# Transformer block with windowed, dilated and memory attention and feed-forward network

A Trainium2 kernel in Tile, and a series of changes to it. Each change is traced through the code, then its result is given.

The kernel projects each 128-token tile on TensorE with weights split into a high and a low F32R part, then runs memory, sliding-window and dilated attention, the output projection and a feed-forward network. `Attn.step` is a software pipeline: a block's transposes and `pv` are issued `d_t` and `d_pv` steps after its scores, with the maximum and the exponentials one and two steps after them if `masked`, and `post` follows `pv`, for `at` five steps after the block entered. `Slots` is a clock in Python: `defer` and `defer_t` postpone the issue of evacuations and stores by ticks, and `bank` empties all but the newest `bufs - 1` pending lists before it hands out a PSUM tile of tag `T`. Dilated results are collected in `OS` tiles of eight blocks, stored to the DRAM scratch `obs`, and read back by `load_b` for `combine`. The framework inserts semaphores for the dependencies it sees in program order, so the order in which the Python code issues reads and writes decides what each read sees.

## The inputs

The reference program's inputs, by name, type and shape:

~~~text
x_prompt: float32 [1, 2048, 1024]
x_sample: float32 [8, 8, 1024]
cache_swa_k: float32 [1, 8, 128, 2, 64]
cache_swa_v: float32 [1, 8, 128, 2, 64]
cache_dil_k: float32 [1, 8, 2048, 6, 64]
cache_dil_v: float32 [1, 8, 2048, 6, 64]
cache_mem_k: float32 [1, 8, 256, 4, 64]
cache_mem_v: float32 [1, 8, 256, 4, 64]
mem_prompt: float32 [1, 256, 1024]
g_pre_mix: float32 [1, 1024]
w_in: float32 [1, 1024, 2048]
sinks: float32 [1, 2, 3]
w_mem_kv: float32 [1, 1024, 512]
w_o: float32 [1, 1024, 1024]
g_post_mix: float32 [1, 1024]
g_pre_ffn: float32 [1, 1024]
w_gate: float32 [1, 1024, 2816]
w_up: float32 [1, 1024, 2816]
w_down: float32 [1, 2816, 1024]
g_post_ffn: float32 [1, 1024]
~~~

## The kernel

This version passes the check below. Parts that the changes do not touch are left out, as marked.

~~~python
import heapq
from contextlib import ExitStack
import numpy as np
import concourse.bass as bass
import concourse.tile as tile
from concourse import mybir
from concourse._compat import with_exitstack
from concourse.masks import make_identity
F32 = mybir.dt.float32
F32R = mybir.dt.float32r
BF16 = mybir.dt.bfloat16
AF = mybir.ActivationFunctionType
OP = mybir.AluOpType
AX = mybir.AxisListType
PSUM = bass.MemoryType.PSUM
DRAM = bass.MemoryType.DRAM
D, SEQ, NB, NS = 1024, 2048, 8, 8
NT = SEQ // 128
TOK = SEQ + NB * NS
KT = D // 128
FF = 2816
NF = FF // 128
EPS = 1e-6
BIG = 3.0e38
NEG = -1.0e30
PAT = (1, 4, 16)
NKA = 640
NKB = 1408
# ... lines 29 to 36 left out
def constants():
# ... lines 38 to 48 left out
    pos = np.concatenate([np.arange(SEQ), np.tile(8192 + np.arange(NS), NB)]).astype(np.float32)
# ... lines 50 to 67 left out
    return {"c_masks": masks, "c_cs": cs.reshape(TOK, 64), "c_sel6": np.tile(sel6, (2, 1)),
            "c_fold": np.tile(np.eye(48, dtype=np.float32), (2, 1)), "c_sel4": sel4, "c_sel2": sel2, "c_smask": sm}
@with_exitstack
def body(ctx, tc, a, o, upto=9, dbg=None):
# ... lines 72 to 74 left out
    cst = ctx.enter_context(tc.tile_pool(name="cst", bufs=1))
    dram = ctx.enter_context(tc.tile_pool(name="dram", bufs=1, space=DRAM))
    def scratch(name, shape, dt=F32):
        return dbg[name] if name in dbg else dram.tile(shape, dt, name=name)
# ... lines 79 to 88 left out
    uts = dram.tile([NT + 1, 128, 2, KT, 128], F32, name="uts")
    hts = dram.tile([128, KT, TOK], F32, name="hts")
    pdk, pdv = o["p_dil_k"], o["p_dil_v"]
    sdk, sdv = o["s_dil_k"], o["s_dil_v"]
    idn = cst.tile([128, 128], F32, name="idn")
    make_identity(nc, idn)
    mhalf = cst.tile([128, 1], F32, name="mhalf")
    nc.gpsimd.memset(mhalf, -0.5)
    cs = cst.tile([128, NT + 1, 2, 32], F32, name="cs")
    gpm = cst.tile([128, KT], F32, name="gpm")
    def xrows(t):
        return a["x_prompt"][t * 128:(t + 1) * 128, :] if t < NT else a["x_sample"]
    def rows(t):
        return 128 if t < NT else 64
    def rstd(pool, ss, m=128):
        v = pool.tile([128, 1], F32, name="rs_v", bufs=3)
        r = pool.tile([128, 1], F32, name="rs_r", bufs=3)
# ... lines 106 to 109 left out
        def __init__(self):
            self.now, self.due, self.n, self.pend, self.last_t = 0, [], 0, [], 0
        def defer(self, k, fn):
            self.n += 1
            heapq.heappush(self.due, (self.now + k, self.n, fn))
        def defer_t(self, steps):
            steps = list(steps)
            self.pend.append(steps)
            def one():
                if steps:
                    steps.pop(0)()
                    if steps:
                        self.defer(1, one)
            self.defer(1, one)
        def flush_t(self, keep=0):
            while len(self.pend) > keep:
                steps = self.pend.pop(0)
                while steps:
                    steps.pop(0)()
        def tick(self):
            self.now += 1
            while self.due and self.due[0][0] <= self.now:
                heapq.heappop(self.due)[2]()
        def flush(self):
            while self.due:
                self.tick()
    sl = Slots()
    def split_w(raw, hi, lo, g=None):
        if g is None:
            nc.scalar.activation(hi, raw, AF.Copy)
            nc.vector.tensor_sub(lo, raw, hi.bitcast(F32))
        else:
            nc.scalar.activation(hi, raw, AF.Copy, scale=g)
            nc.vector.scalar_tensor_tensor(lo, raw, g, hi.bitcast(F32), op0=OP.mult, op1=OP.subtract)
    def rotary(pool, ps, out, t, nh, m):
        w = nh * 64
        t1 = pool.tile([128, 384], F32, name="rt1", bufs=1)
        t2 = pool.tile([128, 384], F32, name="rt2", bufs=1)
# ... lines 148 to 152 left out
        dup = lambda v, s: v[:, :, s:s + 1, :].to_broadcast([m, nh, nd, 32])
        def mul(x, i):
            nc.vector.tensor_mul(x[:m, :w].rearrange("p (a b) -> p a b", b=32), z3, tb(i))
        def last():
# ... lines 157 to 159 left out
    def bank(ps, bufs=2):
        sl.flush_t(bufs - 1)
        sl.last_t = sl.now
        return ps.tile([128, 4, 128], F32, name="T", bufs=bufs)
    def transpose_half(src, dst, m, ps, h):
        pt = bank(ps)
        for j in range(4):
# ... lines 167 to 175 left out
    class Attn:
        def __init__(self, sb, ps, d_t, d_pv, nS, share, masked):
            self.ps = ps
            self.sb, self.d_t, self.d_pv, self.share, self.masked = sb, d_t, d_pv, share, masked
            self.S = [ps.tile([128, 256], F32, name=f"S{i}", bufs=1) for i in range(nS)]
            self.T = ps.tile([128, 256], F32, name="PT", bufs=1)
            self.q, self.n, self.ns = [], 0, 0
        def step(self, b):
            q = self.q
            q.append(b)
            n = len(q) - 1
            def at(d):
                return q[n - d] if n >= d else None
            bt, bv = at(self.d_t), at(self.d_pv)
            bm, be = (at(1), at(2)) if self.masked else (b, b)
            if bt is not None:
                self.transposes(bt)
            if bv is not None:
                self.pv(bv)
                q[n - self.d_pv] = None
            if b is not None:
                if b.get("pre"):
                    b["pre"]()
                self.scores(b)
            if bm is not None:
                self.maximum(bm)
            if be is not None:
                self.exponentials(be)
            if bt is not None:
                self.evacuate(bt)
            if bv is not None and bv["post"]:
                bv["post"]()
# ... lines 208 to 213 left out
        def maximum(self, b):
            b["P"] = P = self.sb.tile([128, 256], F32, name="P", bufs=self.d_t + (not self.masked))[:, :b["nk"]]
# ... lines 216 to 219 left out
        def exponentials(self, b):
            src, scale = (b["P"], -1.0) if self.masked else (b["S"], 1.0)
            nc.scalar.activation(b["P"], src, AF.Exp, bias=b["nm"], scale=scale)
        def transposes(self, b):
            nk = b["nk"]
            pt = self.T
            if self.masked and self.n % 2 and sl.now >= sl.last_t + 3 and not any(sl.pend):
                pt = self.ps.tile([128, 4, 128], F32, name="T", bufs=1).rearrange("p a b -> p (a b)")
            b["T"] = pt = pt[:, :nk]
            for j in range(0, nk, 128):
                nc.tensor.transpose(pt[:, j:j + 128], b["P"][:, j:j + 128], idn)
            self.n += 1
            b["act"] = self.n % self.share[1] < self.share[0]
        def evacuate(self, b):
            PT = b["PT"] = self.sb.tile([128, 256], F32, name="PTs", bufs=self.d_pv - self.d_t + 1)[:, :b["nk"]]
# ... lines 235 to 244 left out
    def stack_q(pt, qt):
        return [lambda: nc.scalar.activation(qt, pt, AF.Copy, scale=0.125),
                lambda: nc.vector.scalar_tensor_tensor(qt[64:128], pt[64:128], 0.125, qt[64:128].bitcast(F32),
                                                       op0=OP.mult, op1=OP.subtract)]
    s1 = tc.alloc_tile_pool(name="s1", bufs=2)
    w1 = tc.alloc_tile_pool(name="w1", bufs=1)
    st0 = tc.alloc_tile_pool(name="st0", bufs=1, side="right")
    ps1 = tc.alloc_tile_pool(name="ps1", bufs=2, space=PSUM)
    W1h = w1.tile([128, KT, NKB], F32R, name="W1h")
    W1l = w1.tile([128, KT, NKB], F32R, name="W1l")
    XT, UT, ZX = {}, {}, {}
    def load_x(t, pool=s1):
        x = XT[t] = pool.tile([128, D], F32, name="x", bufs=2 if pool is s1 else 1)
        nc.sync.dma_start(x[:rows(t)], xrows(t))
    w_in_v = a["w_in"].rearrange("(k p) c -> p k c", p=128)
    w_mem_v = a["w_mem_kv"].rearrange("(k p) c -> p k c", p=128)
    GB = [(640, 384, 0), (1024, 384, 384), (1408, 384, 768), (1792, 256, 1152)]
    def prep_norm(t, junk=None):
        x, m = XT[t], rows(t)
        if t not in UT and junk is None:
            UT[t] = s1.tile([128, 2, KT, 128], F32R, name="uT", bufs=2)
        junk = UT[t][:, 0].rearrange("p k m -> p (k m)") if junk is None else junk
        ss = s1.tile([128, 1], F32, name="ss", bufs=3)
        nc.scalar.activation(junk[:m], x[:m], AF.Square, accum_out=ss[:m])
        r = rstd(s1, ss[:m], m)
        sl.defer(3, lambda: nc.vector.tensor_scalar(x[:m], x[:m], r[:m], None, op0=OP.mult))
    def prep_T(t, h):
        if t not in UT:
            UT[t] = s1.tile([128, 2, KT, 128], F32R, name="uT", bufs=2)
        ut, m = UT[t], rows(t)
        transpose_half(XT[t], ut, m, ps1, h)
        if h == 1:
            sl.defer(3, lambda: nc.sync.dma_start(uts[t, :, :, :, :m], ut[:, :, :, :m].bitcast(F32)))
    def group1(t, g):
        c0, n, h0 = GB[g]
        m, ut = rows(t), UT[t]
        z = ps1.tile([128, 512], F32, name="z", bufs=3)[:m, :n]
# ... lines 282 to 297 left out
        if g < 2:
            zr = s1.tile([128, 384], F32, name="zr", bufs=2)
# ... lines 300 to 303 left out
        elif g == 2:
            zr = s1.tile([128, 384], F32, name="zr", bufs=2)
            sl.defer(1, lambda: nc.scalar.activation(zr[:m, :n], z, AF.Copy))
            sl.defer(3, lambda: store(zr))
        else:
            zr = ZX[t] = s1.tile([128, 4, 2, 64], F32, name="zx", bufs=4)
# ... lines 310 to 313 left out
    KKx = s1.tile([128, 4, 256], F32R, name="KKx", bufs=1)
    KLx = s1.tile([128, 4, 256], F32R, name="KLx", bufs=1)
    MV = s1.tile([128, 2, 4, 66], F32, name="MV", bufs=1)
# ... lines 317 to 319 left out
    def mem_kv():
        raw = {}
        def ld(i):
            raw[i] = s1.tile([128, 256], F32, name="wraw", bufs=3)
            k, c = i // 2, 256 * (i % 2)
            nc.sync.dma_start(raw[i], w_mem_v[:, k, c:c + 256])
        def ldx(i):
            x = s1.tile([128, D], F32, name="xm", bufs=1)
# ... lines 328 to 333 left out
        Wmh = wap.tile([128, KT, NKA], F32R, name="wah")
        Wml = wap.tile([128, KT, NKA], F32R, name="wal")
        for i in range(16):
# ... lines 337 to 340 left out
            yield
            yield
        for i in range(2):
            mt = s1.tile([128, 2, KT, 128], F32R, name="um", bufs=1)
# ... lines 345 to 350 left out
            z = ps1.tile([128, 512], F32, name="z", bufs=3)
# ... lines 352 to 357 left out
            mk = s1.tile([128, 4, 2, 64], F32, name="mk", bufs=1)
            mv = s1.tile([128, 384], F32, name="zr", bufs=2)
# ... lines 360 to 369 left out
            c = slice(i * 128, (i + 1) * 128)
            sl.defer_t([lambda pt=pt, c=c: nc.scalar.activation(KKx[:, :, c], pt, AF.Copy),
                        lambda pt=pt, c=c: nc.vector.tensor_sub(KLx[:, :, c], pt, KKx[:, :, c].bitcast(F32))])
            for _ in range(3 - 3 * i):
                yield
    def x_blocks(t):
# ... lines 376 to 379 left out
        qt = s1.tile([128, 4, 128], F32R, name="qxT", bufs=2)
        sl.defer_t(stack_q(pt, qt))
        ob = {}
        nm = s1.tile([128, 4], F32, name="nmx", bufs=2)
        def blk(h):
            def out():
                if h == 0:
                    ob["O"] = ps1.tile([128, 4, 66], F32, name="O", bufs=1)
                return ob["O"][:, h, :]
            def post():
                O = ob["O"]
                r = s1.tile([128, 4, 1], F32, name="rx", bufs=2)
                nc.vector.reciprocal(r, O[:, :, 64:65])
                ox = s1.tile([128, 4, 64], F32, name="ox", bufs=1)
                nc.vector.tensor_mul(ox, O[:, :, 0:64], r.to_broadcast([128, 4, 64]))
                sl.defer(2, lambda: nc.sync.dma_start(cat[t * 128:(t + 1) * 128, 768:1024], ox.rearrange("p h e -> p (h e)")))
# ... lines 396 to 402 left out
    def load_w(g, kk):
        c0, n, h0 = GB[g]
        raw = RAW0[g, kk] = st0.tile([128, 2, 384], F32, name=f"raw{g % 2}{kk}", bufs=1)
        nc.sync.dma_start(raw[:, :, :n], w_in_v[:, kk:kk + 2, c0:c0 + n])
    def split1(g, kk):
        c0, n, h0 = GB[g]
        raw = RAW0.pop((g, kk))
        for j in range(2):
            split_w(raw[:, j, :n], W1h[:, kk + j, h0:h0 + n], W1l[:, kk + j, h0:h0 + n], gpm[:, kk + j:kk + j + 1])
        if g < 2:
            load_w(g + 2, kk)
    for g in range(2):
        for kk in range(0, KT, 2):
            load_w(g, kk)
        if g == 0:
            load_x(1)
            nc.sync.dma_start(cs[:, :NT].rearrange("p t s e -> p t (s e)"), a["c_cs"][:SEQ].rearrange("(t p) e -> p t e", p=128))
            nc.sync.dma_start(cs[:64, NT].rearrange("p s e -> p (s e)"), a["c_cs"][SEQ:])
            load_x(2, st0)
            UT[2] = st0.tile([128, 2, KT, 128], F32R, name="uT")
    prep_norm(0)
    sl.flush()
    split1(0, 0)
    prep_T(0, 0)
    sl.flush_t()
    split1(0, 2)
    prep_T(0, 1)
    sl.flush_t()
    split1(0, 4)
    prep_norm(1)
    split1(0, 6)
    mem = mem_kv()
    for g in range(4):
        for t in range(3):
            i = 0
            for _ in group1(t, g):
# ... lines 439 to 445 left out
                if g == 2 and t == 2 and i == 6:
                    prep_norm(3, st0.tile([128, 2, 384], F32, name="raw00", bufs=1).rearrange("p a b -> p (a b)").bitcast(BF16)[:, :D])
# ... lines 448 to 457 left out
    wap = tc.alloc_tile_pool(name="wA", bufs=1, side="right")
    WA, rawA = {}, {}
    def load_A(i):
        k, c = i // 3, 256 * (i % 3)
        n = min(256, NKA - c)
        rawA[i] = s1.tile([128, 256], F32, name="wraw", bufs=3)
        nc.sync.dma_start(rawA[i][:, :n], w_in_v[:, k, c:c + n])
    def split_A(i):
# ... lines 466 to 468 left out
        if i == 0:
            WA["h"] = wap.tile([128, KT, NKA], F32R, name="wah")
            WA["l"] = wap.tile([128, KT, NKA], F32R, name="wal")
        split_w(rawA.pop(i)[:, :n], WA["h"][:, k, c], WA["l"][:, k, c], gpm[:, k:k + 1])
    UA = {}
    def load_uT(t, pool):
        m = rows(t)
        UA[t] = pool.tile([128, 2, KT, 128], F32R, name="uT", bufs=2)
        nc.gpsimd.dma_start(UA[t][:, :, :, :m], uts[t, :, :, :, :m])
    mem_alive = True
    pend_x = [0, 1, 2]
    ia = 0
    for t in range(3, NT + 1):
        slot = 0
        for g in range(4):
            for _ in group1(t, g):
# ... lines 485 to 490 left out
                if slot == 1 and t + 1 <= NT:
                    prep_norm(t + 1)
                if slot in (10, 14) and t + 1 <= NT:
                    prep_T(t + 1, int(slot == 14))
                if slot == 20 and t + 2 <= NT:
                    load_x(t + 2)
                if t == NT and slot == 0:
                    load_uT(0, s1)
                if not mem_alive:
                    if (slot % 8 == 3 and len(xq) < 5 or len(pend_x) == 4) and len(pend_x) > (slot > 3):
                        x_blocks(pend_x.pop(0))
                    if slot % 8 == 6 or slot % 4 == 2 and len(xq) > 2:
                        at1.step(xq.pop(0) if xq else None)
                    if ia < 26 and slot % 8 == 0:
                        if ia >= 2:
# ... lines 506 to 515 left out
    s2a = tc.alloc_tile_pool(name="s2a", bufs=2, side="right", reuse_waits="tile")
    KKa = s2a.tile([128, 2, 4, 128], F32R, name="KKa", bufs=1)
    KLa = s2a.tile([128, 2, 4, 128], F32R, name="KLa", bufs=1)
    VA = s2a.tile([128, 4, 2, 66], F32, name="VA", bufs=1)
    PZ = dict(ps=ps1, z=ps1, nz=3, nT=2)
    Aq = []
    def a_dense(t, g, ZT):
        m, slot, ut = rows(t), t % 4, UA[t]
        z = PZ["z"].tile([128, 512], F32, name="z", bufs=PZ["nz"])
        c = slice(320 * g, 320 * g + 320)
# ... lines 526 to 529 left out
        if g == 0:
            ZT[t] = s2a.tile([128, 8, 2, 64], F32, name="za")
# ... lines 532 to 538 left out
        else:
            vt = s2a.tile([64, 2, 64], F32, name="vs", bufs=1)
# ... lines 541 to 555 left out
    QA = {}
    def a_transposes(t, i, ZT):
# ... lines 558 to 561 left out
        if i == 0:
            QA[t] = s2a.tile([128, 6, 128], F32R, name="qa")
            sl.defer_t(stack_q(pt, QA[t][:, 0:4]))
            sl.last_t += 1
            return
        q = stack_q(pt[:, 0:2], QA[t][:, 4:6])
        def k_hi():
            nc.scalar.activation(KKa[:, :, slot, :], pt[:, 2:4], AF.Copy)
        def k_lo():
            nc.vector.tensor_sub(KLa[:, :, slot, :], pt[:, 2:4], KKa[:, :, slot, :].bitcast(F32))
        sl.defer_t([q[0], k_hi, q[1], k_lo])
        sl.last_t += 3
        sl.defer(4, lambda: Aq.extend(a_blocks(t, QA.pop(t))))
    def a_gen():
        ZT = {}
        for t in range(NT + 1):
            for g in range(2):
                n = 0
                for _ in a_dense(t, g, ZT):
                    yield 1
                    n += 1
                    if t and n == 6:
                        while len(Aq) > 6 or sl.now < sl.last_t + 3:
                            yield 0
                        a_transposes(t - 1, g, ZT)
            if t + 2 <= NT:
                load_uT(t + 2, s2a)
    def a_blocks(t, qa):
        slot = t % 4
        nm = s2a.tile([128, 6], F32, name="nma", bufs=3)
        ob = {}
        def blk(h):
            kv = h // 3
            if t == 0:
                nk, ks, mask, vs = 128, slice(0, 1), masks[:, 128:256], [0]
            elif slot:
                nk, ks, mask, vs = 256, slice(slot - 1, slot + 1), masks[:, 0:256], [slot - 1, slot]
            else:
                nk, ks, mask, vs = 256, slice(0, 4, 3), masks[:, 128:384], [0, 3]
            def out():
                if h == 0:
                    ob["O"] = ps2.tile([128, 6, 66], F32, name="OA", bufs=1)
                return ob["O"][:, h, :]
            def post():
                O = ob["O"]
                e = s2a.tile([128, 6, 1], F32, name="ea", bufs=2)
                nc.vector.tensor_sub(e, nm[:, :, None], nsink[:, :, None])
                nc.scalar.activation(e, e, AF.Exp)
                nc.vector.tensor_add(e, O[:, :, 64:65], e)
                nc.vector.reciprocal(e, e)
                oa = s2a.tile([128, 6, 64], F32, name="oa", bufs=2)
                nc.vector.tensor_mul(oa, O[:, :, 0:64], e.to_broadcast([128, 6, 64]))
                sl.defer(1, lambda: nc.sync.dma_start(cat[t * 128:(t + 1) * 128, 0:384], oa.rearrange("p h e -> p (h e)")))
            return dict(nk=nk, oview=lambda x: x.rearrange("p (u j) -> p u j", j=128), q=qa[:, h, :],
                        k1=KKa[:, kv, ks, :], k2=KLa[:, kv, ks, :], mask=mask, init=nsink[:, h:h + 1], nm=nm[:, h:h + 1],
                        v=[VA[:, i, kv, :] for i in vs], out=out, post=post if h == 5 else None,
                        pre=sl.flush_t if h == 0 else None)
        return [blk(h) for h in range(6)]
    BH = {}
    def b_prep(h):
        st = BH[h] = {}
        c = slice(h * 64, h * 64 + 64)
        qv = qscr[:SEQ].rearrange("(t p) c -> p t c", p=128)
        kv = pdk.rearrange("(p t) c -> p t c", t=16)
        loaded = {}
        def load(what, i):
            n = loaded[what, i] = BP[0].tile([128, 8, 2, 64], F32, name="nat", bufs=3)
            src = (qv if what == "q" else kv)[:, 8 * i:8 * i + 8, c]
            for d in range(2):
                nc.sync.dma_start(n[:, :, d, :], src)
        def run(n):
            what, i = "kq"[n // 4], n % 4
            if n == 0:
                for nm in "QKL":
                    st[nm] = BP[h % 2].tile([128, 16, 128], F32R, name="B" + nm)
            s4 = slice(4 * i, 4 * i + 4)
            nat = loaded[what, i // 2]
            pt = bank(PZ["ps"], PZ["nT"])
            for j in range(4):
                nc.tensor.transpose(pt[:, j, :], nat[:, 4 * (i % 2) + j].rearrange("p d e -> p (d e)"), idn)
            if what == "q":
                sl.defer_t(stack_q(pt, st["Q"][:, s4]))
            else:
                sl.defer_t([lambda: nc.scalar.activation(st["K"][:, s4], pt, AF.Copy),
                            lambda: nc.vector.tensor_sub(st["L"][:, s4], pt, st["K"][:, s4].bitcast(F32))])
            if n == 1:
                load("q", 1)
        def loads():
            load("k", 0)
            load("k", 1)
            load("q", 0)
        return [loads] + [lambda n=n: run(n) for n in range(8)]
    def load_V(p, r):
        c = slice(p * 128, p * 128 + 128)
        dst = VB[r][:, :, 1:129]
        if r == 16:
            nc.sync.dma_start(dst, pdv.rearrange("(j c) e -> j c e", c=16)[:, :, c])
            return
        if r == 4:
            v = pdv.rearrange("(b j a c) e -> c b a j e", b=4, j=32, a=4, c=4)
        else:
            v = pdv.rearrange("(b j c) e -> b c j e", b=16, j=8, c=16)[None]
        for i in range(16):
            nc.sync.dma_start(dst[:, i, :], v[i // v.shape[1], i % v.shape[1], :, :, c])
    bn = [0]
    def b_blocks(h):
        st = BH[h]
        even = h % 2 == 0
        Q = st["Q"].rearrange("p t j -> p (t j)")
        os_ = {}
        def blk(pi, r, i):
# ... lines 673 to 695 left out
            if e == 0:
                os_["t"] = s2.tile([128, 8, 66], F32, name="OS", bufs=3)
            OS = os_["t"]
            n = bn[0]
            bn[0] += 1
            def store():
# ... lines 702 to 705 left out
                elif r == 4:
                    dst = obs[pi].rearrange("(b i c) h e -> i c b h e", b=4, c=4)[:, 2 * u:2 * u + 2, :, h, :]
                    for q in range(2):
                        nc.sync.dma_start(dst[:, q], OS[:, 4 * q:4 * q + 4])
                else:
                    e0 = e - 3 if h == 5 else 0
                    dst = obs[pi].rearrange("(b i) h e -> i b h e", i=128)[:, 8 * u + e0:8 * u + e + 1, h, :]
                    nc.sync.dma_start(dst, OS[:, e0:e + 1])
            def post():
                if n % 4 == 3:
                    nc.scalar.activation(OS[:, e - 3:e + 1, 0:65], OB[:, :, 0:65], AF.Copy)
                if e == 7 or e == 3 and r == 1 and h == 5:
                    sl.defer(1, store)
                if i == 15 and h in (1, 3):
                    load_V(h // 2 + 1, r)
            return dict(nk=nk, oview=oview, q=Q[:, qs], k1=keys(st["K"]), k2=keys(st["L"]),
                        mask=mask, init=BIG, nm=OS[:, e, 65:66],
                        v=[VB[r][:, x, 0:65] if even else VB[r][:, x, 65:130] for x in vs],
                        out=lambda: OB[:, n % 4, 0:65], post=post, pre=sl.flush_t if i == 0 else None)
        for pi, r in sorted(enumerate(PAT), reverse=(PAT[0] == 1) == (h == 5)):
            for i in range(16):
                yield blk(pi, r, i)
    WO, R = {}, {}
    def bcast(pool, name, src, m=128):
        g = pool.tile([128, D], F32, name=name, bufs=1)
        nc.sync.dma_start(g[:m], bass.AP(tensor=src.tensor, offset=src.offset, ap=[[0, m], [1, D]]))
        return g
    CT, BST, CTT, X3, HN = {}, {}, {}, {}, {}
    def load_a(t):
        c, r0 = R["s"].tile([128, 512], F32, name="ca", bufs=3), t * 128
# ... lines 736 to 738 left out
    def load_b(t):
        r0 = t * 128
        b = BST[t] = R["s"].tile([128, 3, 6, 66], F32, name="bst", bufs=2)
        nc.sync.dma_start(b.rearrange("p a h e -> p a (h e)"), obs[:, r0:r0 + 128].rearrange("a p h e -> p a (h e)"))
        c = CT[t, 1] = R["s"].tile([128, 512], F32, name="cb", bufs=2)
        nc.sync.dma_start(c[:, :128], cat[r0:r0 + 128, 896:])
    def load_x3(t):
        X3[t] = R["n"].tile([128, D], F32, name="x3")
        nc.sync.dma_start(X3[t], xrows(t))
    def combine(t):
        b, ct = BST.pop(t), CT[t, 1]
        nt = R["s"].tile([128, 6], F32, name="c_nt", bufs=2)
        w = R["s"].tile([128, 3, 6], F32, name="c_w", bufs=2)
        l = R["s"].tile([128, 3, 6], F32, name="c_l", bufs=2)
        den = R["s"].tile([128, 6], F32, name="c_d", bufs=2)
        nm = b[:, :, :, 65]
        def s0():
            nc.vector.tensor_tensor(nt, nm[:, 0], nm[:, 1], op=OP.min)
            nc.vector.tensor_tensor(nt, nt, nm[:, 2], op=OP.min)
            nc.vector.tensor_sub(w, nt[:, None, :].to_broadcast([128, 3, 6]), nm)
            nc.scalar.activation(w, w, AF.Exp)
        def s1():
            nc.vector.tensor_mul(l[:, :, 0::2], w[:, :, 0::2], b[:, :, 0::2, 0])
            nc.vector.tensor_mul(l[:, :, 1::2], w[:, :, 1::2], b[:, :, 1::2, 64])
            nc.vector.tensor_add(den, l[:, 0], l[:, 1])
            nc.vector.tensor_add(den, den, l[:, 2])
            nc.vector.reciprocal(den, den)
            nc.vector.tensor_mul(w, w, den[:, None, :].to_broadcast([128, 3, 6]))
        def ov(par):
            return b[:, :, par::2, 1:65] if par == 0 else b[:, :, par::2, 0:64]
        def mul(par, eng):
            wv = w[:, :, par::2, None].to_broadcast([128, 3, 3, 64])
            eng.tensor_mul(ov(par), ov(par), wv)
        def add(par):
            cv = ct[:, 128:].rearrange("p (h e) -> p h e", e=64)[:, par::2]
            nc.vector.tensor_add(cv, ov(par)[:, 0], ov(par)[:, 1])
            nc.vector.tensor_add(cv, cv, ov(par)[:, 2])
        return [s0, s1, lambda: mul(0, nc.gpsimd if t > 1 else nc.vector), lambda: mul(1, nc.vector), lambda: add(1), lambda: add(0)]
    def split_T(src, dst, m, pt):
        for j in range(4):
            nc.tensor.transpose(pt[:, j, :m], src[:m, j * 128:(j + 1) * 128], idn[:m, :m])
        return [lambda: nc.scalar.activation(dst[:, 0, :, :m], pt[:, :, :m], AF.Copy),
                lambda: nc.vector.tensor_sub(dst[:, 1, :, :m], pt[:, :, :m], dst[:, 0, :, :m].bitcast(F32))]
    def cat_T(t, i):
        CTT[t, i] = R["s"].tile([128, 2, 4, 128], F32R, name=f"ctT{i}", bufs=2)
        pt = bank(PZ["ps"], PZ["nT"])
        sl.defer_t(split_T(CT.pop((t, i)), CTT[t, i], 128, pt))
    HT3 = {}
    def h_half(src, dst, m, pt, h):
        for j in range(4):
            k = 4 * h + j
            nc.tensor.transpose(pt[:, j, :m], src[:m, k * 128:(k + 1) * 128], idn[:m, :m])
        return [lambda: nc.scalar.activation(dst[:, 4 * h:4 * h + 4, :m], pt[:, :, :m], AF.Copy)]
    def h_T(t, h):
        if h == 0:
            HT3[t] = R["n"].tile([128, KT, 128], F32, name="hT3")
# ... lines 795 to 798 left out
    def norms(t, m, pool, mix, ss, x, gpo, gpre, d):
        x1 = pool.tile([128, D], F32, name="x1")
        h = pool.tile([128, D], F32, name="hn")
        HN[t] = h
        rr = {}
        def sq(hf):
            junk = pool.tile([128, D], BF16, name="junk3")
            nc.scalar.activation(junk[:m, :512], mix[hf][:m], AF.Square, accum_out=ss[:m, hf:hf + 1])
        def r1():
            nc.gpsimd.tensor_add(ss[:m, 0:1], ss[:m, 0:1], ss[:m, 1:2])
            rr[0] = rstd(pool, ss[:m, 0:1], m)
        def stt(hf):
            c = slice(512 * hf, 512 * hf + 512)
            nc.vector.scalar_tensor_tensor(x1[:m, c], mix[hf][:m], rr[0][:m], gpo[:m, c], op0=OP.mult, op1=OP.mult)
        def add(hf):
            c = slice(512 * hf, 512 * hf + 512)
            nc.gpsimd.tensor_add(x1[:m, c], x1[:m, c], x()[:m, c])
        def sq2():
            junk = pool.tile([128, D], BF16, name="junk3")
# ... lines 818 to 828 left out
    MIX = {}
    def outproj(t, i):
        ctT = CTT.pop((t, i))
        if i == 0:
            pool, tag, nb = (psz, "z", 2) if t % 3 == 0 and t < NT - 1 else (PZ["ps"], "mix", 4)
            MIX[t] = [pool.tile([128, 512], F32, name=tag, bufs=nb) for _ in range(2)]
        mix = MIX[t]
        for hf in range(2):
            c = slice(512 * hf, 512 * hf + 512)
            for j in range(4):
                if i and hf == 1 and j == 3:
                    ss = R["n"].tile([128, 3], F32, name="ss3", bufs=3)
# ... lines 841 to 845 left out
    def tail_gen():
        R["raw"] = tc.alloc_tile_pool(name="w3r", bufs=2, reuse_waits="tile")
        R["n"] = tc.alloc_tile_pool(name="s3n", bufs=1, side="right", reuse_waits="tile")
        w3 = WO["pool"] = tc.alloc_tile_pool(name="w3", bufs=1, side="right", reuse_waits="tile")
        R["s"] = tc.alloc_tile_pool(name="s3", bufs=1, side="right", reuse_waits="tile")
        WO["h"] = w3.tile([128, KT, D], F32R, name="Woh")
        WO["l"] = w3.tile([128, KT, D], F32R, name="Wol")
        raw = {}
        def ld(i):
            if i < KT:
                raw[i] = R["raw"].tile([128, D], F32, name="w3r", bufs=2)
                nc.sync.dma_start(raw[i], a["w_o"][K3[i] * 128:K3[i] * 128 + 128, :])
# ... lines 858 to 865 left out
        for i in range(KT):
            hi, lo, rw = WO["h"][:, K3[i]], WO["l"][:, K3[i]], raw.pop(i)
            if i % 2:
                nc.scalar.activation(hi, rw, AF.Copy)
            else:
                nc.gpsimd.tensor_copy(hi, rw)
            nc.gpsimd.tensor_sub(lo, rw, hi.bitcast(F32))
            ld(i + 2)
            if i == 4:
# ... lines 875 to 884 left out
    load_uT(1, s2a)
    nc.gpsimd.memset(VA[:, :, :, 64:66], 1.0)
    ag = a_gen()
    na = 0
    while pend_x or xq:
# ... lines 890 to 901 left out
    s2 = tc.alloc_tile_pool(name="s2", bufs=2, reuse_waits="tile")
    psz = tc.alloc_tile_pool(name="psz", bufs=2, space=PSUM, side="right", reuse_waits="tile")
    ps2 = tc.alloc_tile_pool(name="ps2", bufs=1, space=PSUM, reuse_waits="tile")
    PZ.update(ps=ps2, z=psz, nz=2, nT=1)
    at = Attn(s2, ps2, 3, 5, 2, (2, 3), True)
    OB = ps2.tile([128, 4, 66], F32, name="OB")
    masks = s2.tile([128, 896], F32, name="masks", bufs=1)
    nc.sync.dma_start(masks, a["c_masks"])
    nsink = s2.tile([128, 6], F32, name="nsink", bufs=1)
    nc.sync.dma_start(nsink, bass.AP(tensor=a["sinks"].tensor, offset=a["sinks"].offset, ap=[[0, 128], [1, 6]]))
    nc.gpsimd.tensor_scalar(nsink, nsink, -1.0, None, op0=OP.mult)
    VB = {}
    for r in PAT:
        VB[r] = s2.tile([128, 16, 130], F32, name=f"VB{r}", bufs=1)
        nc.gpsimd.memset(VB[r][:, :, 0:130:129], 1.0)
    BP = {1: tc.alloc_tile_pool(name="bo", bufs=1, reuse_waits="tile")}
    BP[0] = tc.alloc_tile_pool(name="be", bufs=1, reuse_waits="tile")
# ... lines 919 to 938 left out
    for h in range(6):
# ... lines 940 to 942 left out
        for n, blk in enumerate(b_blocks(h)):
# ... lines 944 to 948 left out
            for x in todo:
# ... lines 950 to 967 left out
                elif tail is not None:
                    next(tail, None)
            if n > 4 * (8 - len(prep)) + 12 and prep and sl.now >= sl.last_t + 3:
                prep.pop(0)()
            if h == 5 and n in (42, 43):
                load_b(n - 42)
# ... lines 974 to 977 left out
    for _ in tail:
        sl.tick()
    for _ in range(5):
        at.step(None)
        sl.tick()
    sl.flush()
    R["raw"].release()
# ... lines 985 to 993 left out
    sfA = tc.alloc_tile_pool(name="sfA", bufs=2, reuse_waits="tile")
    GROUPS = [(0, 768), (768, 640), (1408, 704)]
    CH = [(0, 4), (4, 8), (8, 11), (11, 14), (14, 18), (18, 22)]
    hT = sfA.tile([128, 2, KT, 768], F32R, name="hT", bufs=1)
    class Weights:
        def __init__(self, jobs, load, split, nraw, nw, lag):
            self.jobs, self.load, self.split, self.nraw, self.nw, self.lag = jobs, load, split, nraw, nw, lag
            self.ld = self.sp = self.used = 0
            self.raw, self.w, self.at = {}, {}, {}
# ... lines 1003 to 1017 left out
        def get(self, n):
            assert self.sp > n, (n, self.sp, self.ld, self.used)
            return self.w[n]
        def done(self, n):
            self.w.pop(n)
            assert self.used == n
# ... lines 1024 to 1028 left out
    def load_g(kind, x, f):
        raw = sfA.tile([128, KT, 128], F32, name="rawg", bufs=2)
# ... lines 1031 to 1036 left out
    def split_g(raw, kind, x, f):
# ... lines 1038 to 1040 left out
        else:
            w = sfA.tile([128, 2, KT, 128], F32R, name="wg", bufs=2)
# ... lines 1043 to 1045 left out
    WG = Weights(jobs_g, load_g, split_g, 2, 2, 8)
    ps3 = tc.alloc_tile_pool(name="ps3", bufs=2, space=PSUM, reuse_waits="tile")
# ... lines 1048 to 1051 left out
    cb = dict(zip(range(12), combine(0) + combine(1)))
    n = 0
    for t in (1, 2):
        for _ in outproj(t, 0):
            sl.tick()
            if n in cb:
                cb[n]()
            if n == 2:
                cat_T(2, 0)
            if n == 8:
# ... lines 1062 to 1064 left out
    E = NT - 3
# ... lines 1066 to 1119 left out
    O_AT = (1, 4)
    sf = tc.alloc_tile_pool(name="sf", bufs=1, reuse_waits="tile")
    PS = {}
    gpf = bcast(sf, "gpf", a["g_post_ffn"])
    Y = sf.tile([128, 6, D], F32, name="y")
    SSY = sf.tile([128, 6, 2], F32, name="ssy", bufs=2)
    sg = sf.tile([128, 768], F32, name="sg")
# ... lines 1127 to 1135 left out
    def load_d(kind, ch, k):
        raw = sf.tile([128, 512], F32, name="rawd", bufs=3)
        nc.sync.dma_start(raw, a["w_down" if kind == "d" else "w_o"][k * 128:k * 128 + 128, 512 * ch:512 * ch + 512])
        return raw
    def split_d(raw, *job):
        w = sf.tile([128, 2, 512], F32R, name="wd", bufs=5)
# ... lines 1142 to 1144 left out
    WD = Weights(jobs_d, load_d, split_d, 3, 5, 6)
    ACTS = {}
    def gu(gi, f):
        t0, nt = GROUPS[gi]
        hn = nt // 2
        for x in range(2):
            n = WG.used
            w = WG.get(n)
            if x == 1:
                ACTS[f] = sf.tile([128, 2, 768], F32R, name="act", bufs=4)
            for hf in range(2):
                c = slice(hf * hn, hf * hn + hn)
                z = psz.tile([128, 512], F32, name="z", bufs=2)[:, :hn]
# ... lines 1158 to 1163 left out
                else:
                    A = ACTS[f]
# ... lines 1166 to 1174 left out
    def load_x1(gi, i, pool=None, bufs=1):
        r0 = GROUPS[gi][0] + 128 * i
        m = min(128, TOK - r0)
        X1F[i] = (pool or sf).tile([128, D], F32, name="x1f", bufs=bufs)
        nc.sync.dma_start(X1F[i][:m], x1s[r0:r0 + m, :])
    def down(gi, ci):
# ... lines 1181 to 1184 left out
        for ch in range(2):
            cs_ = slice(512 * ch, 512 * ch + 512)
            n0 = WD.used
            for i in range(nm):
# ... lines 1189 to 1191 left out
                pd = PS["b"].tile([128, 512], F32, name="pd", bufs=3)[:128 if stack else m]
# ... lines 1193 to 1218 left out
    def finish(gi, i, m, ch):
# ... lines 1220 to 1224 left out
        def sq():
            junk = sf.tile([128, 512], BF16, name="junkf", bufs=1)
            nc.scalar.activation(junk[:m], y[:, cc[ch]], AF.Square, accum_out=ss[:, ch:ch + 1])
        def r():
            nc.gpsimd.tensor_add(ss[:, 0:1], ss[:, 0:1], ss[:, 1:2])
            st["r"] = rstd(sf, ss[:, 0:1], m)
        def gain():
            nc.gpsimd.tensor_mul(y[:, cc[0]], y[:, cc[0]], gpf[:m, cc[0]])
        def stt(h):
            c = cc[h]
            if h == 0:
                nc.vector.scalar_tensor_tensor(y[:, c], y[:, c], st["r"][:m], X1F[i][:m, c], op0=OP.mult, op1=OP.add)
            else:
                nc.vector.scalar_tensor_tensor(y[:, c], y[:, c], st["r"][:m], gpf[:m, c], op0=OP.mult, op1=OP.mult)
        def add():
            (nc.vector if end and i >= 4 else nc.gpsimd).tensor_add(y[:, cc[1]], y[:, cc[1]], X1F[i][:m, cc[1]])
        def out():
            nc.sync.dma_start(o["y_p"][r0:r0 + m, :] if r0 < SEQ else o["y_s"], y)
        sl.defer(2, sq)
        if ch == 0:
            sl.defer(4 if end else 4 + 18 * i, gain)
        else:
            d = int(m == 128) if end else 20 * i + 16
            if not end:
                sl.defer(d - 10, lambda: load_x1(gi, i))
            for k, f in ((3, r), (5, lambda: stt(0)), (6, lambda: stt(1)), (8 if end and i < 4 else 7, add)):
                sl.defer(d + k, f)
            sl.defer(d + (9 if end else 11), out)
    def pick(pool, O, sel, r, nh, m, dst):
        t = pool.tile([48, 6, 64], F32, name="pk", bufs=1)
        u = pool.tile([48, 64], F32, name="pku", bufs=2)
# ... lines 1256 to 1259 left out
    def sbank():
        return PS["b"].tile([128, 512], F32, name="sT", bufs=2)
    def const(pool, name, m, w, c0=0):
        c = pool.tile([m, w], F32, name=name)
        nc.sync.dma_start(c, a["c_" + name][:, c0:c0 + w])
        return c
    def gen_x(ss):
        sel4 = const(ss, "sel4", 32, 4)
        qn = ss.tile([64, 256], F32, name="sxq", bufs=1)
        nc.sync.dma_start(qn, qxs)
        Qx = ss.tile([128, 2, 64, 4], F32, name="Qx")
        nc.gpsimd.memset(Qx, 0.0)
        K_, V_ = {}, {}
        def ld(b):
            if b < NB:
                K_[b] = ss.tile([128, 2, 256], F32, name="sxk", bufs=2)
                V_[b] = ss.tile([128, 2, 256], F32, name="sxv", bufs=2)
                nc.sync.dma_start(K_[b], a["cache_mem_k"][b].rearrange("(t p) c -> p t c", p=128))
                nc.sync.dma_start(V_[b], a["cache_mem_v"][b].rearrange("(t p) c -> p t c", p=128))
# ... lines 1279 to 1289 left out
        for b in range(NB):
# ... lines 1291 to 1296 left out
            kT = ss.tile([128, 2, 256], F32, name="sxkT", bufs=1)
# ... lines 1298 to 1302 left out
            P = ss.tile([32, 256], F32, name="sxP", bufs=1)
            st = ss.tile([32, 2], F32, name="sxs", bufs=2)
# ... lines 1305 to 1310 left out
            PT = ss.tile([128, 2, 32], F32, name="sxPT", bufs=1)
            nc.vector.tensor_copy(PT.rearrange("p a b -> p (a b)"), pt[:, :64])
            yield
            O = sbank()
# ... lines 1315 to 1320 left out
    def gen_a(ss):
        sel2, smask = const(ss, "sel2", 48, 2), const(ss, "smask", 48, 136, 408)
        qn = ss.tile([64, 6, 2, 64], F32, name="saq", bufs=1)
        for d in range(2):
            nc.sync.dma_start(qn[:, :, d, :], qas.rearrange("n (h e) -> n h e", e=64))
        kn = ss.tile([64, 128], F32, name="sakn", bufs=1)
        nc.sync.dma_start(kn, kas)
        ns = ss.tile([48, 1], F32, name="nsk")
        nc.sync.dma_start(ns, bass.AP(tensor=a["sinks"].tensor, offset=a["sinks"].offset, ap=[[0, 8], [1, 6], [1, 1]]))
        Qa = ss.tile([128, 64, 6], F32, name="Qa")
        nc.gpsimd.memset(Qa, 0.0)
        K_ = {}
        def ld(b):
            if b < NB:
                k = ss.tile([128, 128], F32, name="sak", bufs=2)
                v = ss.tile([128, 128], F32, name="sav", bufs=2)
                vn = ss.tile([8, 128], F32, name="savn", bufs=2)
                nc.sync.dma_start(k, a["cache_swa_k"][b])
                nc.sync.dma_start(v, a["cache_swa_v"][b])
                nc.sync.dma_start(vn, vas[8 * b:8 * b + 8])
                K_[b] = k, v, vn
# ... lines 1342 to 1353 left out
        knT = ss.tile([128, 64], F32, name="saknT")
# ... lines 1355 to 1357 left out
        for b in range(NB):
# ... lines 1359 to 1362 left out
            kT = ss.tile([128, 128], F32, name="sakT", bufs=1)
# ... lines 1364 to 1368 left out
            P = ss.tile([48, 136], F32, name="saP", bufs=1)
            st = ss.tile([48, 3], F32, name="sas", bufs=2)
# ... lines 1371 to 1378 left out
            PT = ss.tile([128, 2, 48], F32, name="saPT", bufs=1)
# ... lines 1380 to 1384 left out
            O = sbank()
# ... lines 1386 to 1390 left out
    def gen_b(ss):
        sel6, fold, smask = const(ss, "sel6", 96, 6), const(ss, "fold", 96, 48), const(ss, "smask", 48, 408)
        PTz = ss.tile([128, 13, 2, 48], F32R, name="PTz")
        zero = ss.tile([128, 384], F32, name="sbk0", bufs=1)
# ... lines 1395 to 1397 left out
        def products(k, q, out, m):
            t = ss.tile([128, 2, 384], F32, name="sbt", bufs=2)
            nc.gpsimd.tensor_mul(t[:m], k, q)
            sl.defer(5, lambda: nc.vector.tensor_reduce(out, t[:m].rearrange("p i (h e) -> p i h e", e=64), axis=AX.X, op=OP.add))
        def load_q(r0, g, m, ap):
            q = ss.tile([128, 2, 384], F32, name="sbq", bufs=2)
# ... lines 1404 to 1409 left out
        kn = ss.tile([128, 384], F32, name="sbk0", bufs=1)
        nc.sync.dma_start(kn[:64], knew)
        snT = ss.tile([64, 8, 6], F32, name="sbsnT", bufs=1)
# ... lines 1413 to 1426 left out
        sn = ss.tile([48, 64], F32, name="sbsn")
# ... lines 1428 to 1431 left out
        def near(c, b):
            if b < NB:
                t = K0[id(c), b] = ss.tile([128, 384], F32, name="sbk0", bufs=1)
# ... lines 1435 to 1438 left out
        def fetch():
            if seq:
                c, b, kind, i = key = seq.pop(0)
                c = kc if c == "k" else vc
                t = RAW[key] = ss.tile([128, 2, 384], F32, name="sbk", bufs=3)
# ... lines 1444 to 1455 left out
        for b in range(NB):
            sT = ss.tile([128, 3, 8, 6], F32, name="sbsT", bufs=1)
            vn = ss.tile([8, 384], F32, name="sbvn", bufs=1)
# ... lines 1459 to 1480 left out
            P = ss.tile([48, 408], F32, name="sbP", bufs=1)
            st = ss.tile([48, 3], F32, name="sbs", bufs=2)
# ... lines 1483 to 1492 left out
            def split(i):
                key = ("v", b, "m", (i - 1) // 2) if 0 < i < 5 else ("v", b, "f", (i - 5) // 2)
                raw = RAW[key][:, (i - 1) % 2] if i else K0[id(vc), b]
                w = parts[i] = ss.tile([128, 2, 384], F32R, name="sbv", bufs=3)
# ... lines 1497 to 1514 left out
            PTn = ss.tile([8, 48], F32, name="sbPn", bufs=1)
# ... lines 1516 to 1530 left out
            O = PS["b"].tile([128, 512], F32, name="sO", bufs=1)[:, :384]
# ... lines 1532 to 1545 left out
            t = ss.tile([128, 2, 384], F32, name="sbt", bufs=2)[:96, 0].rearrange("p (h e) -> p h e", e=64)
            u = ss.tile([96, 64], F32, name="pku", bufs=2)
# ... lines 1548 to 1552 left out
            u2 = ss.tile([48, 64], F32, name="pkv", bufs=2)
# ... lines 1554 to 1556 left out
    def sample():
        for gen in (gen_x, gen_a, gen_b):
            ss = tc.alloc_tile_pool(name="ss", bufs=1, side="right", reuse_waits="tile")
# ... lines 1560 to 1562 left out
    def sample_tail():
        st = PS["st"]
        ct = st.tile([64, D], F32, name="cts")
        nc.sync.dma_start(ct, cat[SEQ:, :])
        x = st.tile([128, D], F32, name="xs")
        nc.sync.dma_start(x[:64], a["x_sample"])
        gpo, gpre = bcast(st, "gpos", a["g_post_mix"], 64), bcast(st, "gpres", a["g_pre_ffn"], 64)
        ctT = st.tile([128, 2, KT, 64], F32R, name="ctTs")
        def trans(src, dst, split):
            for h in range(2):
                pt = sbank().rearrange("p (k m) -> p k m", m=128)[:, :4]
# ... lines 1574 to 1587 left out
    def o_stream(S):
        _, st, x, gpo, gpre, ctT, trans = S
        ss = st.tile([128, 3], F32, name="sss")
        mix = []
        for ch in range(2):
            z = PS["b"].tile([128, 512], F32, name="pd", bufs=3)
# ... lines 1594 to 1603 left out
        def end():
            h = HN[NT]
            hs = st.tile([128, KT, 64], F32, name="hTs")
# ... lines 1607 to 1609 left out
            PS["sx"] = tc.alloc_tile_pool(name="sx", bufs=6, side="right", reuse_waits="tile")
# ... lines 1611 to 1620 left out
    S = {}
    nslot = 0
    def tick():
        n = PS["n"] = PS.get("n", 0) + 1
        sl.tick()
        WG.advance()
        WD.advance()
        if n in (15, 17, 28, 30):
            h_T(14 + (n > 20), n in (17, 30))
        if n == 40:
            sl.flush_t()
            ps3.release()
            R["n"].release()
            PS["b"] = tc.alloc_tile_pool(name="psf", bufs=2, space=PSUM, reuse_waits="tile")
        if n > 64 and n % (4 if n < 968 else 5) == 0 and "done" not in PS:
            if next(sam, 0) == 0:
                PS["done"] = True
                PS["st"] = tc.alloc_tile_pool(name="st", bufs=1, side="right", reuse_waits="tile")
                S["t"] = sample_tail()
        if "t" in S:
            next(S["t"][0], None)
        if n % 24 == 12 and shifts:
            nc.sync.dma_start(*shifts.pop(0))
    for gi in range(3):
        for ci, (f0, f1) in enumerate(CH):
            with_o = (gi, ci) == O_AT
            if with_o:
                while "go" not in PS:
# ... lines 1649 to 1671 left out
INS = {"x_prompt": (SEQ, D), "x_sample": (64, D), "cache_swa_k": (8, 128, 128), "cache_swa_v": (8, 128, 128),
# ... lines 1673 to 1676 left out
OUTS = {"y_p": (SEQ, D), "y_s": (64, D), "p_swa_k": (128, 128), "p_swa_v": (128, 128), "p_dil_k": (SEQ, 384),
        "p_dil_v": (SEQ, 384), "p_mem_k": (256, 256), "p_mem_v": (256, 256), "s_swa_k": (8, 128, 128),
        "s_swa_v": (8, 128, 128), "s_dil_k": (8, 2048, 384), "s_dil_v": (8, 2048, 384)}
SHAPES = {"y_p": (1, SEQ, D), "y_s": (8, 8, D), "p_swa_k": (1, 1, 128, 2, 64), "p_swa_v": (1, 1, 128, 2, 64),
# ... lines 1681 to 1687 left out
def kernel(**inputs):
# ... lines 1689 to 1692 left out
    a = {k[3:]: nc.dram_tensor(k, v.shape, mybir.dt.from_np(v.dtype), kind="ExternalInput").ap() for k, v in arrays.items()}
    o = {k: nc.dram_tensor(f"out_{k}", s, F32, kind="ExternalOutput").ap() for k, s in OUTS.items()}
# ... lines 1695 to 1699 left out
~~~

## The check

Each version is built for the chip and then run in the instruction-level simulator with its race detector on. The run must end, and the outputs must be finite and agree with the reference within bounds. A version can fail by a data race (a PSUM bank conflict among them), a semaphore race, a deadlock, NaN or inf, wrong values, a read of memory that it has not written, or a refusal by the build. The simulator fills memory that was never written with NaN and refuses most reads of bytes that still belong to an earlier tile. Tile gives a tile its slot at its first write; tiles of one tag take their slots in the order in which the code first writes them, while other ready work may be reordered; a deadlock over slots is found when the kernel is built.

## Change 1, to the kernel above

~~~diff
--- before.py
+++ after.py
@@ -708,9 +708,8 @@
                     for q in range(2):
                         nc.sync.dma_start(dst[:, q], OS[:, 4 * q:4 * q + 4])
                 else:
-                    e0 = e - 3 if h == 5 else 0
-                    dst = obs[pi].rearrange("(b i) h e -> i b h e", i=128)[:, 8 * u + e0:8 * u + e + 1, h, :]
-                    nc.sync.dma_start(dst, OS[:, e0:e + 1])
+                    dst = obs[pi].rearrange("(b i) h e -> i b h e", i=128)[:, 8 * u:8 * u + 8, h, :]
+                    nc.sync.dma_start(dst, OS)
             def post():
                 if n % 4 == 3:
                     nc.scalar.activation(OS[:, e - 3:e + 1, 0:65], OB[:, :, 0:65], AF.Copy)
~~~

The r == 1 branch of `store` now always sends the whole `OS` tile to eight blocks of `obs`, replacing the slice that began at `e0` for h == 5, and the trigger in `post` stays as it was. Two things are to be checked: whether every column of `OS` that `store` reads has been written each time it runs, and whether `obs` holds final rows when `load_b` reads them.

`OS` is `[128, 8, 66]` with `bufs=3`, one tile per eight blocks. `post` fills it four blocks at a time with `OS[:, e - 3:e + 1, 0:65]`: the call at e == 3 writes blocks 0 to 3, and only the call at e == 7 writes blocks 4 to 7. For h == 5 and r == 1 the trigger still queues `store` at e == 3, and `sl.defer(1, store)` issues it one tick later. `post` of e == 7 is four steps later. The DMA now names all of `OS`, so per partition it reads 4 × 65 values that this tile has not written, in a slot that an earlier `OS` tile filled.

Head 5 takes r in the order 16, 4, 1, so r == 1 covers n of 32 to 47. Blocks 0 and 1 go out with the store queued at n = 35 + 5 = 40, ahead of `load_b` at 42 and 43, so that place holds.

On a chip the e == 7 store would overwrite the stale rows; only the simulator's rule is broken, and it refuses the read at the e == 3 store.

Verdict: it reads memory that it has not written, or goes out of bounds.

Result: the version read memory that it had not written, or went out of bounds.

~~~text
RuntimeError: Attempt to read data for sbuf tensor OS_10078 (id: 1493) accessed memory that's potentially conflicting with
  - OS_9755 (line 697, id: 1427)
~~~

## Change 2, to the kernel above

~~~diff
--- before.py
+++ after.py
@@ -708,13 +708,12 @@
                     for q in range(2):
                         nc.sync.dma_start(dst[:, q], OS[:, 4 * q:4 * q + 4])
                 else:
-                    e0 = e - 3 if h == 5 else 0
-                    dst = obs[pi].rearrange("(b i) h e -> i b h e", i=128)[:, 8 * u + e0:8 * u + e + 1, h, :]
-                    nc.sync.dma_start(dst, OS[:, e0:e + 1])
+                    dst = obs[pi].rearrange("(b i) h e -> i b h e", i=128)[:, 8 * u:8 * u + 8, h, :]
+                    nc.sync.dma_start(dst, OS)
             def post():
                 if n % 4 == 3:
                     nc.scalar.activation(OS[:, e - 3:e + 1, 0:65], OB[:, :, 0:65], AF.Copy)
-                if e == 7 or e == 3 and r == 1 and h == 5:
+                if e == 7:
                     sl.defer(1, store)
                 if i == 15 and h in (1, 3):
                     load_V(h // 2 + 1, r)
@@ -773,7 +772,7 @@
             cv = ct[:, 128:].rearrange("p (h e) -> p h e", e=64)[:, par::2]
             nc.vector.tensor_add(cv, ov(par)[:, 0], ov(par)[:, 1])
             nc.vector.tensor_add(cv, cv, ov(par)[:, 2])
-        return [s0, s1, lambda: mul(0, nc.gpsimd if t > 1 else nc.vector), lambda: mul(1, nc.vector), lambda: add(1), lambda: add(0)]
+        return [s0, s1, lambda: mul(0, nc.gpsimd), lambda: mul(1, nc.vector), lambda: add(1), lambda: add(0)]
     def split_T(src, dst, m, pt):
         for j in range(4):
             nc.tensor.transpose(pt[:, j, :m], src[:m, j * 128:(j + 1) * 128], idn[:m, :m])
@@ -865,10 +864,7 @@
         part = None
         for i in range(KT):
             hi, lo, rw = WO["h"][:, K3[i]], WO["l"][:, K3[i]], raw.pop(i)
-            if i % 2:
-                nc.scalar.activation(hi, rw, AF.Copy)
-            else:
-                nc.gpsimd.tensor_copy(hi, rw)
+            nc.gpsimd.tensor_copy(hi, rw)
             nc.gpsimd.tensor_sub(lo, rw, hi.bitcast(F32))
             ld(i + 2)
             if i == 4:
@@ -969,8 +965,8 @@
                     next(tail, None)
             if n > 4 * (8 - len(prep)) + 12 and prep and sl.now >= sl.last_t + 3:
                 prep.pop(0)()
-            if h == 5 and n in (42, 43):
-                load_b(n - 42)
+            if h == 5 and n > 45:
+                load_b(n - 46)
             if n == 45:
                 nxt = b_prep(h + 2) if h < 4 else []
                 if nxt:
@@ -1635,6 +1631,7 @@
         if n > 64 and n % (4 if n < 968 else 5) == 0 and "done" not in PS:
             if next(sam, 0) == 0:
                 PS["done"] = True
+                print("sample done", n) if dbg else None
                 PS["st"] = tc.alloc_tile_pool(name="st", bufs=1, side="right", reuse_waits="tile")
                 S["t"] = sample_tail()
         if "t" in S:
@@ -1645,6 +1642,7 @@
         for ci, (f0, f1) in enumerate(CH):
             with_o = (gi, ci) == O_AT
             if with_o:
+                print("O_AT at", PS["n"], "done" in PS, "go" in PS) if dbg else None
                 while "go" not in PS:
                     tick()
                 os_ = o_stream(S["t"])
~~~

The r == 1 results of head 5 are stored once per eight blocks, `load_b` moves to n of 46 and 47, and more of `combine` and the `w_o` split goes to GpSimd. Two things are to be checked: whether the `obs` rows read by `load_b` are stored earlier in program order, and whether `mul` and the `hi` copy keep their operands and results valid on `nc.gpsimd`.

Head 5 takes r in the order 16, 4, 1, so its r == 1 blocks are passes 32 to 47. `load_b(0)` and `load_b(1)` need r == 1 blocks 0 and 1, both in the first of its `OS` tiles. That tile's e == 7 block is pass 39; with `d_pv` of 5 its `post` runs at pass 44, and `sl.defer(1, store)` issues the store one tick later, before `n > 45` first holds at 46. By then the activations of e == 3 and e == 7 have written columns 0 to 64 of all eight blocks, and column 65 is each block's `nm`. The r == 4 blocks end at pass 31 and are stored by 37. Each read of `obs` therefore follows its writes in program order.

`mul` works on `bst` and `c_w` tiles, and the copy on `w3r` and `Woh` tiles, all from SBUF pools; the Trainium skill's PSUM page bars GpSimd from PSUM, and none of these lies there. `mul(0, ...)` writes columns 1:65 of even heads and `mul(1, ...)` columns 0:64 of odd heads, so they are disjoint. `tensor_sub(lo, rw, hi.bitcast(F32))` reads the `hi` that the copy wrote, a tracked dependency.

Verdict: it passes the check.

Result: the version passed the check.

## Change 3, on top of change 2

~~~diff
--- before.py
+++ after.py
@@ -965,12 +965,14 @@
                     next(tail, None)
             if n > 4 * (8 - len(prep)) + 12 and prep and sl.now >= sl.last_t + 3:
                 prep.pop(0)()
-            if h == 5 and n > 45:
-                load_b(n - 46)
+            if h == 5 and n in (42, 43):
+                load_b(n - 42)
             if n == 45:
                 nxt = b_prep(h + 2) if h < 4 else []
                 if nxt:
                     nxt.pop(0)()
+    if dbg:
+        print("A end", n_end, nslot, tail is None, len(Aq), ag is None)
     for _ in tail:
         sl.tick()
     for _ in range(5):
~~~

The two `load_b` calls of head 5 move from n of 46 and 47 to 42 and 43, and a debug print is added. Two things are to be checked: whether `store` has issued the head 5 rows of `obs` before `load_b` reads them, and whether the `bst` and `cb` tiles can take their slots in `R["s"]` at the new point.

In the version it starts from, `store` is queued by `if e == 7:` alone, once per eight blocks. Head 5 takes r == 1 last, on passes 32 to 47, and rows 0 to 255 of that pattern are blocks 0 and 1 of its first `OS` tile. The e == 7 block of that tile is pass 39. Its `post` needs five further entries in `q`, which is pass 44, and the store comes one tick after that.

`load_b(0)` now runs at pass 42 and `load_b(1)` at 43, when at most blocks 40 to 43 have followed block 39. The read of `obs[:, r0:r0 + 128]` thus precedes the write in program order, and for head 5 and r == 1 dependency tracking has no earlier write to wait for. Heads 0 to 4 and r of 16 and 4 are already stored; what is missing is one pattern of three for one head of six, 128 rows of 66 values, still NaN.

`bst` and `cb` have two buffers each and t takes the values 0 and 1, so the slots are free. The first `load_b` fetches unwritten `obs` rows.

Verdict: it produces NaN or inf.

Result: the version produced NaN or inf.

~~~text
NonfiniteError: obs_70 has 8448 nan elements, 5.555555555555555%
~~~

## Change 4, on top of change 2

~~~diff
--- before.py
+++ after.py
@@ -713,7 +713,7 @@
             def post():
                 if n % 4 == 3:
                     nc.scalar.activation(OS[:, e - 3:e + 1, 0:65], OB[:, :, 0:65], AF.Copy)
-                if e == 7:
+                if e == 7 or e == 3 and r == 1 and h == 5:
                     sl.defer(1, store)
                 if i == 15 and h in (1, 3):
                     load_V(h // 2 + 1, r)
@@ -721,7 +721,7 @@
                         mask=mask, init=BIG, nm=OS[:, e, 65:66],
                         v=[VB[r][:, x, 0:65] if even else VB[r][:, x, 65:130] for x in vs],
                         out=lambda: OB[:, n % 4, 0:65], post=post, pre=sl.flush_t if i == 0 else None)
-        for pi, r in sorted(enumerate(PAT), reverse=(PAT[0] == 1) == (h == 5)):
+        for pi, r in enumerate(PAT):
             for i in range(16):
                 yield blk(pi, r, i)
     WO, R = {}, {}
@@ -965,18 +965,20 @@
                     next(tail, None)
             if n > 4 * (8 - len(prep)) + 12 and prep and sl.now >= sl.last_t + 3:
                 prep.pop(0)()
-            if h == 5 and n > 45:
-                load_b(n - 46)
             if n == 45:
                 nxt = b_prep(h + 2) if h < 4 else []
                 if nxt:
                     nxt.pop(0)()
+    if dbg:
+        print("A end", n_end, nslot, tail is None, len(Aq), ag is None)
     for _ in tail:
         sl.tick()
     for _ in range(5):
         at.step(None)
         sl.tick()
     sl.flush()
+    load_b(0)
+    load_b(1)
     R["raw"].release()
     BP[1].release()
     ps2.release()
@@ -1045,16 +1047,16 @@
     R["gpo"] = bcast(R["n"], "gpo", a["g_post_mix"])
     R["gpre"] = bcast(R["n"], "gpre", a["g_pre_ffn"])
     load_x3(0)
-    cb = dict(zip(range(12), combine(0) + combine(1)))
+    cb = dict(zip(range(3, 15), combine(0) + combine(1)))
     n = 0
     for t in (1, 2):
         for _ in outproj(t, 0):
             sl.tick()
             if n in cb:
                 cb[n]()
-            if n == 2:
+            if n == 4:
                 cat_T(2, 0)
-            if n == 8:
+            if n == 10:
                 cat_T(0, 1)
             n += 1
     sl.flush_t()
~~~

Head 5 takes the patterns in `PAT` order, `store` also fires at e == 3, both `load_b` calls follow the final flush, and the `combine` steps start three slots later. Two things are to be checked: whether each part of `OS` is written before a `store` reads it, and whether `combine(0)` has finished writing `CT[0, 1]` before `cat_T(0, 1)` transposes it.

`store` in the r == 1 branch sends the whole of `OS`, `nc.sync.dma_start(dst, OS)`, and the new trigger queues it at e == 3 as well as at e == 7 for head 5. `post` at e == 3 has written `OS[:, 0:4, 0:65]`; blocks 4 to 7 are written by `post` at e == 7, four blocks later, while the store is issued after one tick. In `PAT` order r == 1 is head 5's first pattern, so this happens on its first `OS` tile. With `bufs=3` and six `OS` tiles used by head 4 alone, that tile sits in a slot that an earlier `OS` tile filled. The DMA reads at least 4 × 65 values per partition that do not belong to it.

`cb` now maps n of 3 to 14. `combine(0)` has six steps, n of 3 to 8, and its last write to `CT[0, 1]`, `add(0)`, is at 8; `cat_T(0, 1)` is at 10, so this place holds.

On a chip the e == 7 store would replace the stale rows before `load_b`, so only the simulator's rule is broken; it refuses the e == 3 store.

Verdict: it reads memory that it has not written, or goes out of bounds.

Result: the version read memory that it had not written, or went out of bounds.

~~~text
RuntimeError: Attempt to read data for sbuf tensor OS_9626 (id: 1402) accessed memory that's potentially conflicting with
  - OS_9119 (line 697, id: 1322)
~~~
